# A change to a kernel

A Trainium2 kernel in Tile. Each change is traced through the code before it is run; then its result is given, and at the end why.

## The inputs

From the reference program:

~~~python
D_MODEL = 1024
BATCH = 1
SEQ = 1024
DEPTH = 1
GRID_W = 64
CTX_LEN = 256
N_MIXERS = 2
CONV_WIDTH = 3
GLA_HEADS = 4
GLA_DK_TOT = D_MODEL // 2
GLA_DV_TOT = D_MODEL
GLA_DK = GLA_DK_TOT // GLA_HEADS
GLA_DV = GLA_DV_TOT // GLA_HEADS
GLA_GATE_RANK = 16
GLA_TAU = 16.0
GLA_CHUNK = 64
D_FF = -(-8 * D_MODEL // (3 * 256)) * 256
N_ADA = 6
EPS = 1e-6
kernel_name = "hybrid_conv_gla_diffusion_trunk"
_drawn_inputs = setup_inputs
def setup_inputs(seed: int = 0) -> dict:
    key = jax.random.key(seed)
    ks = jax.random.split(key, 24)
    n_conv = (DEPTH + N_MIXERS - 1) // N_MIXERS
    n_gla = DEPTH // N_MIXERS
    nrm = lambda k, shape, s: jax.random.normal(k, shape, jnp.float32) * s
    d = D_MODEL
    return {
        "x": nrm(ks[0], (BATCH, SEQ, d), 1.0),
        "c": nrm(ks[1], (BATCH, d), 1.0),
        "ctx": nrm(ks[2], (BATCH, CTX_LEN, d), 1.0),
        "c_ctx": nrm(ks[3], (d,), 1.0),
        "ada_w": nrm(ks[4], (DEPTH, d, N_ADA * d), 0.5 * d ** -0.5),
        "ada_b": nrm(ks[5], (DEPTH, N_ADA * d), 0.01),
        "norm1_g": 1.0 + nrm(ks[6], (DEPTH, d), 0.02),
        "norm2_g": 1.0 + nrm(ks[7], (DEPTH, d), 0.02),
        "conv_w_in": nrm(ks[8], (n_conv, d, 3 * d), d ** -0.5),
        "conv_w": nrm(ks[9], (n_conv, CONV_WIDTH, d), CONV_WIDTH ** -0.5),
        "conv_w_out": nrm(ks[10], (n_conv, d, d), d ** -0.5),
        "gla_w_in": nrm(ks[11], (n_gla, d, 2 * GLA_DK_TOT + 2 * GLA_DV_TOT), d ** -0.5),
        "gla_b_r": nrm(ks[12], (n_gla, GLA_DV_TOT), 0.01),
        "gla_w_a1": nrm(ks[13], (n_gla, 2, d, GLA_GATE_RANK), d ** -0.5),
        "gla_w_a2": nrm(ks[14], (n_gla, 2, GLA_GATE_RANK, GLA_DK_TOT), GLA_GATE_RANK ** -0.5),
        "gla_b_a": nrm(ks[15], (n_gla, 2, GLA_DK_TOT), 0.01),
        "gla_norm_g": 1.0 + nrm(ks[16], (n_gla, GLA_DV), 0.02),
        "gla_w_out": nrm(ks[17], (n_gla, GLA_DV_TOT, d), GLA_DV_TOT ** -0.5),
        "ffn_w_in": nrm(ks[18], (DEPTH, d, 2 * D_FF), d ** -0.5),
        "ffn_w_out": nrm(ks[19], (DEPTH, D_FF, d), D_FF ** -0.5),
        "final_g": 1.0 + nrm(ks[20], (d,), 0.02),
    }
def setup_inputs(seed=0):
    import zlib
    import numpy as np
    out = dict(_drawn_inputs(seed))
    spreads = {}
    factors = {'ada_b': 3.418, 'norm1_g': 4.455, 'norm2_g': 34.029, 'final_g': 8.688}
    for name, (base, spread) in spreads.items():
        noise = np.random.default_rng([zlib.crc32(name.encode()), seed]).standard_normal(out[name].shape)
        drawn = base * np.exp(spread * noise) if base else spread * noise
        out[name] = __import__('jax').numpy.asarray(drawn.astype(out[name].dtype))
    for name, factor in factors.items():
        out[name] = (out[name] * factor).astype(out[name].dtype)
    return out
~~~

## The kernel

This version passes the check below. Parts that the changes do not touch are left out, as marked.

~~~python
import itertools
from contextlib import ExitStack, nullcontext
import concourse.bass as bass
import concourse.tile as tile
from concourse import mybir
from concourse.masks import make_identity
from concourse._compat import with_exitstack
F32 = mybir.dt.float32
F32R = mybir.dt.float32r
AF = mybir.ActivationFunctionType
ALU = mybir.AluOpType
ENG = mybir.EngineType
P = 128
H = 512
GRID_W = 64
EPS = 1e-6
TERMS = ((0, 0), (0, 1), (1, 0))
@with_exitstack
def trunk_kernel(ctx: ExitStack, tc: tile.TileContext, x, c, ada_w, ada_b, norm1_g, norm2_g,
# ... lines 20 to 22 left out
    T, D = x.shape
    KD = D // P
    KH = KD // 2
    NT = T // P
    TH = H // P
    FF = ffn_w_out.shape[1]
    NF = FF // P
    FH = NF // 2
# ... lines 31 to 34 left out
    sb = ctx.enter_context(tc.tile_pool(name="sb", bufs=1))
    dram = ctx.enter_context(tc.tile_pool(name="dram", bufs=1, space=bass.MemoryType.DRAM))
    psp = ctx.enter_context(tc.tile_pool(name="psp", bufs=8, space=bass.MemoryType.PSUM))
    def f(ap):
        return ap.bitcast(F32)
    def t_s(name, shape, dt=F32):
        return sb.tile(shape, dt, name=name, tag="s", bufs=32)
    def t_sr(name, shape):
        return t_s(name, shape, F32R)
    def t_wop(name, shape):
        return sb.tile(shape, F32R, name=name, tag="wop", bufs=8)
    def t_wraw(name, shape):
        return sb.tile(shape, F32, name=name, tag="wraw", bufs=5)
    def t4(name, shape=None):
        return sb.tile(shape or [P, D], F32, name=name, tag="t4", bufs=3)
    def t2(name, shape=None):
        return sb.tile(shape or [P, H], F32, name=name, tag="t2", bufs=6)
    def tiny(name):
        return sb.tile([P, 1], F32, name=name, tag="tiny", bufs=8)
    def bank(name):
        return psp.tile([P, H], F32, name=name, tag="ps")
    def sub(o, a, b):
        return nc.vector.tensor_tensor(o, a, b, op=ALU.subtract)
    def add(o, a, b):
        return nc.vector.tensor_tensor(o, a, b, op=ALU.add)
    def mul(o, a, b):
        return nc.vector.tensor_tensor(o, a, b, op=ALU.mult)
    def split(hi, lo, raw):
        nc.scalar.copy(hi, raw)
        sub(lo, raw, f(hi))
# ... lines 65 to 82 left out
        ps = bank(f"{name}_ps")
# ... lines 84 to 94 left out
        for _ in range(n):
# ... lines 96 to 112 left out
        ps = bank("cols_ps")
# ... lines 114 to 158 left out
    class AdaRow:
# ... lines 160 to 173 left out
        def sums(self, n):
# ... lines 175 to 177 left out
            elif n == 2:
                acc = self.acc = t2(f"{self.name}_acc", [P, self.nj, self.w]) if self.paired else r0
                add(acc, r0, r1)
                low, high = slice(0, P // 2), slice(P // 2, P)
# ... lines 182 to 245 left out
    QUARTER = {(0, 0): "11", (0, 1): "12", (1, 0): "21", (1, 1): "22"}
    A = {}
    def a_tiles(name, kp):
        A[name, kp] = [t_sr(f"A{name}{s}{kp}", [P, 2, H]) for s in "hl"]
        return A[name, kp]
    def operand(name, kp, raw):
        split(*a_tiles(name, kp), raw)
# ... lines 253 to 278 left out
    def h_of(k, h):
        hi, lo = A[QUARTER[h, k // KH], k % KH // 2]
        return hi[:, k % 2, :], lo[:, k % 2, :]
    def modulate1(k, h, vector=False):
        o, by, plus = xT[h][k // 2][:, k % 2, :], scale1[:, k:k + 1], shift1[:, k:k + 1]
# ... lines 284 to 289 left out
    def modulate1_both(k, raw=None):
        o, by, plus = xT[0][k // 2][:, k % 2, :], scale1[:, k:k + 1], shift1[:, k:k + 1]
        nc.scalar.activation(h_of(k, 0)[0], o, AF.Identity, scale=by, bias=plus)
        nc.vector.tensor_scalar(o if raw is None else raw, o, by, plus, op0=ALU.mult, op1=ALU.add)
    def low1(k, h):
        hi, lo = h_of(k, h)
# ... lines 296 to 300 left out
    for kp in range(2):
# ... lines 302 to 316 left out
    def term0(k, pair, terms=range(3)):
        if pair not in xbank:
            xbank[pair] = bank("x%d_%d" % pair)
        for i in terms:
            wi, hi = TERMS[i]
# ... lines 322 to 334 left out
        (i, j), ps = pair, xbank.pop(pair)
# ... lines 336 to 346 left out
    class First:
# ... lines 348 to 353 left out
        def weights(self, half):
            self.w = [t_wop("wf%s%d_%d_%d" % ((s, half) + self.pair), [P, KH, P]) for s in "hl"]
            split(*self.w, self.raw[:, half * KH:(half + 1) * KH, :])
        def products(self, half):
            if half == 0:
                xbank[self.pair] = bank("x%d_%d" % self.pair)
            for k in range(KH):
                for i, (wi, hi) in enumerate(TERMS):
                    nc.tensor.matmul(xbank[self.pair], lhsT=self.w[wi][:, k, :], rhs=h_of(half * KH + k, 0)[hi],
                                     start=(half == 0 and k == 0 and i == 0), stop=(half == 1 and k == KH - 1 and i == 2),
                                     skip_group_check=True)
            if half == 0:
                save_p1(self.pair, t2("p1_%d_%d" % self.pair))
            else:
                first_done(self.pair)
    vd = dram.tile([KD, P, T], F32, name="vd")
    class Mixes:
        PLAN = (("P5", "S1"), ("P6", "S2"), ("P7", "S3"), ("P4", "22"), ("P3", "S4"))
        SUMS = {"P5": ("11", "12", "11"), "P6": ("11", "22", "11"), "P7": ("12", "22", "12"), "P4": ("21", "21", "11")}
# ... lines 373 to 386 left out
        def sum(self, pname):
            b = self.raw
            if pname in self.SUMS:
                o, x, y = self.SUMS[pname]
                sub(b[o], b[x], b[y])
        def split(self, pname):
            w = self.w[pname] = [t_wop(f"B{pname}{s}_m{self.n}", [P, KH, 2 * P]) for s in "hl"]
            split(*w, self.raw[self.SUMS[pname][0] if pname in self.SUMS else "22"])
        def product(self, q, a):
# ... lines 396 to 398 left out
            for k in range(KH):
                for n, (wi, hi) in enumerate(TERMS):
                    nc.tensor.matmul(self.ps[a], lhsT=self.w[pname][wi][:, k, a * P:(a + 1) * P],
                                     rhs=A[aname, k // 2][hi][:, k % 2, :],
                                     start=(q == 0 and k == 0 and n == 0), stop=(k == KH - 1 and n == 2),
                                     skip_group_check=q > 0)
        def after(self, q, a):
            (i, j), ps = self.pairs[a], self.ps[a]
            if q == 0:
                if a == 0:
                    self.z5 = [None] * 2
                self.z5[a] = t2(f"z5_{self.n}_{a}")
                nc.scalar.copy(self.z5[a], ps)
                nc.scalar.copy(ps, self.p1[:, a])
                if j == 2:
                    for n in range(2):
                        mixed[i, n] = t_s(f"u{i}_{n}", [P, 2, H])
                    nc.sync.dma_start(mixed[i, 0][:, 0, :], aside[len(PAIRS) + i])
            elif q == 1:
                add(self.p1[:, a], ps, self.z5[a])
            elif q == 2:
# ... lines 420 to 422 left out
                else:
                    add(self.z5[a], ps, self.z5[a])
                    mul(to, to, self.z5[a])
            elif q == 3:
                self.put(mixed[i, 0][:, 1, :], ps, j)
                nc.scalar.copy(ps, self.p1[:, a])
# ... lines 429 to 433 left out
        def put(self, to, ps, j):
            if j == 2:
                nc.scalar.copy(to, ps)
            else:
                mul(to, ps, to)
    class Convolution:
        def __init__(self, i):
            self.i, self.cv = i, {}
        def load(self):
            self.gate = t2(f"gate11_{self.i}")
            nc.sync.dma_start(self.gate, aside[len(PAIRS) + KH + self.i])
        def step(self, n, k):
            i = self.i
            ct = i + n * KH
            cw = [cwc[:, t * KD + ct:t * KD + ct + 1] for t in range(3)]
            u = mixed[i, n].rearrange("p h (r w) -> p (h r) w", w=GRID_W)
            if k == 0:
                self.cv[n] = t_s(f"cv{i}_{n}", [P, 2, H])
                nc.scalar.mul(self.cv[n], mixed[i, n], cw[1])
                return
            cv = self.cv[n].rearrange("p h (r w) -> p (h r) w", w=GRID_W)
            o, src, by = (cv[:, :, 1:], u[:, :, :-1], cw[0]) if k == 1 else (cv[:, :, :-1], u[:, :, 1:], cw[2])
            nc.vector.scalar_tensor_tensor(o, src, by, o, op0=ALU.mult, op1=ALU.add)
            if k == 2:
                mixed[i, n] = self.cv[n]
                if n == 0:
                    mul(self.cv[0][:, 0, :], self.cv[0][:, 0, :], self.gate)
    class Pair:
        PLAN = {"P1": ("X", "11"), "P6": ("X", "S2"), "P7": ("X", "S3"), "P4": ("X", "22"), "P2": ("Y", "12"),
                "P5": ("Z", "S1"), "P3": ("Z", "S4")}
        def __init__(self, name, columns, where=t_wraw):
            self.name, self.w, self.banks, self.raw, self.done = name, {}, {}, [], []
            for j, src in enumerate(columns):
# ... lines 467 to 489 stand in the diff
                if first:
                    self.banks[into] = bank(f"{into}_{self.name}")
# ... lines 492 to 497 stand in the diff
                                                  stop=(kp == 1 and kk == 1 and i == 2),
                                                  skip_group_check=not first)
                self.last_mm = mm.ins
                self.done.append(name)
                self.after(name, ps)
        def after(self, name, ps):
            if name == "P1":
                self.e = t4(f"e_{self.name}")
                self.p1, self.u2 = self.e[:, :H], self.e[:, H:]
                nc.scalar.copy(self.p1, ps)
            elif name == "P6":
                nc.scalar.copy(self.u2, ps)
            elif name == "P7":
                self.u3 = t2(f"u3_{self.name}")
                nc.scalar.copy(self.u3, ps)
                if "Z" in self.banks:
                    self.c22(self.banks["Z"], self.u3)
            elif name == "P5" and "P7" in self.done:
                self.c22(ps, self.u3)
            elif name == "P2":
                self.c11(ps, self.p1)
            elif name == "P4":
                self.c21(ps)
            elif name == "P3":
# ... lines 522 to 525 left out
    def in_turn(pairs, count, between=None):
        prev, pairs = None, itertools.islice(pairs, count)
        for p in itertools.chain(pairs, [None]):
            started = p is not None and "X" in p.banks
            if p is not None:
                if started and "P6" not in p.w:
                    p.weights()
                p.products("P6" if started else "P1")
            if prev is not None:
                prev.products("P4", "P3")
                if between:
                    between(prev)
            if p is not None:
                count -= 1
                if "P6" not in p.w:
                    p.weights()
                for name in ("P2", "P6", "P5", "P7") if count else ("P6", "P2", "P7", "P5"):
                    if name not in p.done:
                        p.products(name)
            prev = p
    def operands(raw):
        s1 = [t_wraw(f"S1_{kp}", [P, 2, H]) for kp in range(2)]
        for kp in range(2):
            add(s1[kp], raw[1][kp], raw[1][kp + 2])
            operand("S1", kp, s1[kp])
        yield
        for kp in range(2):
            sub(s1[kp], s1[kp], raw[0][kp])
            operand("S2", kp, s1[kp])
        yield
        for kp in range(2):
            sub(raw[1][kp], raw[0][kp], raw[1][kp])
            operand("S3", kp, raw[1][kp])
        yield
        for kp in range(2):
            sub(raw[0][kp + 2], raw[0][kp + 2], s1[kp])
            operand("S4", kp, raw[0][kp + 2])
        yield
    g_rows = [dram.tile([1, 1, D], F32, name=f"g{n}_row") for n in (1, 2)]
    rows3 = dram.tile([1, 2, D], F32, name="rows3")
    pieces = [(2, 1, 0, H), (2, 1, H, H)] + [(3, 2, d0, 2 * P) for d0 in range(0, D, 2 * P)]
    pending = []
    def start_piece(p, tile):
        with tc.issue_after(p.last_load):
            a = AdaRow(*pieces.pop(0))
# ... lines 571 to 573 left out
        pending.append(a)
    x1d = dram.tile([T, D], F32, name="x1d")
    x1_ss = cst.tile([P, 2 * NT], F32, name="x1_ss")
    h2 = [[None] * KH, [None] * KH]
    xr = {}
    def h2_pair(t):
        h, ts = t // TH, slice((t % TH) * P, (t % TH + 2) * P)
        for g in range(KH):
            ps = bank(f"x1T{t}_{g}")
            for i in range(2):
                for n in range(2):
                    k = 2 * g + i
                    nc.tensor.transpose(ps[:, (2 * i + n) * P:(2 * i + n + 1) * P], xr[t + n][:, k * P:(k + 1) * P], ident)
            if t % TH == 0:
                h2[h][g] = t_s(f"h2_{g}_{h}", [P, 2, H])
            for i in range(2):
                k = 2 * g + i
                o, src = h2[h][g][:, i, ts], ps[:, 2 * i * P:2 * (i + 1) * P]
                if i:
                    nc.scalar.activation(o, src, AF.Identity, scale=scale2[:, k:k + 1], bias=shift2[:, k:k + 1])
                else:
                    nc.vector.tensor_scalar(o, src, scale2[:, k:k + 1], shift2[:, k:k + 1], op0=ALU.mult, op1=ALU.add)
    def columns2():
        rows = t2("rows3s")[:2 * KD, :P]
        nc.gpsimd.dma_start(rows, rows3.rearrange("o j (k p) -> (o j k) p", p=P))
        ps = bank("cols3")
        nc.tensor.transpose(ps[:, :2 * KD], rows, ident[:2 * KD, :2 * KD])
        add(shift2, ps[:, :KD], ab[:, 3 * KD:4 * KD])
        add(scale2, ps[:, KD:2 * KD], ab1[:, 4 * KD:5 * KD])
        mul(scale2, scale2, g2c)
    order = [ft for i in range(FH) for ft in (i, i + FH)]
    class Gate(Pair):
# ... lines 606 to 613 stand in the diff
            self.sa = t2(f"sa_{self.ft}")
            add(self.sa, ps, p1)
            nc.scalar.activation(self.sa, self.sa, AF.Silu)
        def c21(self, ps):
            self.sc = t2(f"sc_{self.ft}")
            nc.scalar.activation(self.sc, ps, AF.Silu)
        def c22(self, ps, u3):
            add(u3, ps, u3)
        def c12(self, ps, u2):
            add(u2, ps, u2)
        def finish(self):
# ... lines 625 to 630 stand in the diff
        ada[0].load()
        ada[0].load()
        load0(0)
        more = []
        def next_loads(k):
            if k < KD:
                ada.append(Ada(k, (5, 6, 7) if k == 1 else ()))
                ada[k].load()
                ada[k].load()
                load0(k)
            elif k == KD:
                xs.extend(Tokens(TH + i) for i in range(TH))
            elif k == KD + 1:
# ... lines 644 to 646 left out
            elif k == KD + 2:
# ... lines 648 to 658 left out
        for i in range(TH):
# ... lines 660 to 672 left out
            xs[i].copies(*(range(KH) if i < TH - 2 else range(2) if i < TH - 1 else (0,)))
# ... lines 674 to 676 left out
        ada[0].total("sum")
# ... lines 678 to 680 left out
        ada_ps.append(bank("ada_ps"))
# ... lines 682 to 782 left out
        def sum_of(name, kp):
            r11, r12, r21, r22 = xT[0][kp], xT[0][kp + 2], xT[1][kp], xT[1][kp + 2]
# ... lines 785 to 787 left out
            elif name == "S2":
                sub(s1[kp], s1[kp], r11)
            elif name == "S3":
                sub(r21, r11, r21)
            elif name == "S4":
                sub(r12, r12, s1[kp])
        def split_of(name, kp):
            operand(name, kp, {"S1": s1[kp], "S2": s1[kp], "S3": xT[1][kp], "S4": xT[0][kp + 2], "22": xT[1][kp + 2]}[name])
        ms = [Mixes(n) for n in range(6)]
        xs[TH + 2].scale()
        more[1].weights(0)
        copied(TH)
        more[0].products(0)
        more[2].weights(0)
# ... lines 802 to 804 left out
        more[1].products(0)
        xs[TH + 3].scale()
        more[3].weights(0)
# ... lines 808 to 810 left out
        more[2].products(0)
        more[4].weights(0)
# ... lines 813 to 816 left out
        more[3].products(0)
        more[0].weights(1)
        sum_of("S1", 0)
        more[4].products(0)
# ... lines 821 to 823 left out
        for n in range(2):
            for name in ("11", "12"):
                ms[n].load(name, t_s)
        more[1].weights(1)
        split_of("S1", 0)
        more[0].products(1)
        more[2].weights(1)
        sum_of("S1", 1)
        more[1].products(1)
        more[3].weights(1)
        split_of("S1", 1)
        ms[0].sum("P5")
        for n in range(2):
            for name in ("22", "21"):
                ms[n].load(name)
            ms[n].load("p1")
        more[4].weights(1)
        more[2].products(1)
        ms[0].split("P5")
        ms[1].sum("P5")
        more[3].products(1)
        ms[1].split("P5")
        sum_of("S2", 0)
        more[4].products(1)
        nc.scalar.copy(halves_r, halves)
        conv = [Convolution(i) for i in range(KH)]
        rows = [AdaRow(*p) for p in pieces]
# ... lines 851 to 857 stand in the diff
        for n in range(2, 6):
            for q, p in enumerate(("P5", "P6", "P7", "P4", "P3")):
                at[10 * n + 2 * q - 6] = (n, p)
        before = ("S2", 0)
        def sum_item(i):
            if i in at:
                (sum_of if isinstance(at[i][0], str) else lambda n, p: ms[n].sum(p))(*at[i])
        def split_item(i):
            item = at.get(i, ("S2", 0) if i < 0 else None)
            if item is None:
                return
            if item[0] == "22":
                split_of("22", 0)
                split_of("22", 1)
            elif isinstance(item[0], str):
                split_of(*item)
            else:
                ms[item[0]].split(item[1])
        def also(t, *units):
            ahead[t][1].extend(units)
        def loads(t, *units):
            ahead[t][0].extend(units)
# ... lines 880 to 885 left out
        for i, at6 in enumerate((((17, 17, 22), (19, 19, 21)), ((30, 30, 32), (28, 28, 31)),
                                 ((37, 41, 42), (44, 46, 49)), ((50, 51, 52), (53, 54, 55)))):
            loads(at6[0][0] - 2, conv[i].load)
            for n in range(2):
                for k, t in enumerate(at6[n]):
                    also(t, lambda i=i, n=n, k=k: conv[i].step(n, k))
# ... lines 892 to 897 left out
        for r, (at_load, at_scale, at_sum) in enumerate(ROWS):
            for k in range(4):
                loads(at_load[k], lambda r=r, k=k: rows[r].load(t_s if k or r in (0, 3) else t4))
                also(at_scale[k], lambda r=r, k=k: rows[r].scale(k))
                also(at_sum[k], lambda r=r, k=k: rows[r].sums(k))
            if r == 1:
                loads(at_sum[3] - 3, rows[r].load_bias)
                also(at_sum[3] + 2, lambda r=r: rows[r].row(g_rows[0], True))
            elif r in (3, 4):
                also(at_sum[3] + 2, lambda r=r: rows[r].row(rows3))
        wr, wop, vop = {}, {}, {}
        quarter = conv_w_out.rearrange("(n i p) d -> i p n d", n=2, p=P)
        def w_load(name, where):
            dh, kh = int(name[0]) - 1, int(name[1]) - 1
            for kp in range(2):
                wr[name, kp] = where[kp](f"wo{name}_{kp}", [P, 2, H])
                nc.sync.dma_start(wr[name, kp], quarter[2 * kh + kp][:, :, dh * H:(dh + 1) * H])
        def w_scale(name, kp):
            d0 = (int(name[0]) - 1) * H
            mul(wr[name, kp], wr[name, kp], g1[:, None, d0:d0 + H].broadcast_to([P, 2, H]))
        def w_high(pname, name, kp):
            wop[pname, kp] = [t_sr(f"wo{s}_{pname}_{kp}", [P, 2, H]) for s in "hl"]
            nc.scalar.copy(wop[pname, kp][0], wr[name, kp])
        def w_low(pname, name, kp):
            hi, lo = wop[pname, kp]
            sub(lo, wr[name, kp], f(hi))
        def w_sum(o, x, y, kp, op=sub):
            op(wr[o, kp], wr[x, kp], wr[y, kp])
        vr = {}
        def v_load(h):
            for kp in range(2):
                o = t_s(f"v1{h}_{kp}", [P, 2, H])
# ... lines 930 to 935 left out
        def v_high(pname, name, kp):
            vop[pname, kp] = [t_wop(f"v{s}_{pname}_{kp}", [P, 2, H]) for s in "hl"]
            for n, raw in v_parts(name, kp):
                nc.scalar.copy(vop[pname, kp][0][:, n, :], raw)
        def v_low(pname, name, kp):
            hi, lo = vop[pname, kp]
            for n, raw in v_parts(name, kp):
                sub(lo[:, n, :], raw, f(hi)[:, n, :])
        def v_sum(o, x, y, kp):
            ps = [v_parts(name, kp) for name in (o, x, y)]
            for n in range(2) if any(len(p) > 1 for p in ps) else (slice(0, 2),):
                sub(*[p[0][1][:, n, :] if len(p) == 1 else p[n][1] for p in ps])
        YPLAN = {"P1": "X", "P2": "Y", "P5": "Z", "P6": "X", "P7": "X", "P4": "X", "P3": "Z"}
        ybank, x1a, x1b, ss, rstd = {}, {}, {}, {}, {}
        L, R = slice(0, H), slice(H, D)
        def y_product(pname, j, between=None):
            into = YPLAN[pname]
            first = pname in ("P1", "P2", "P5", "P3")
# ... lines 954 to 962 stand in the diff
                                         start=first and kp == 0 and n == 0 and i == 0, stop=kp == 1 and n == 1 and i == 2,
                                         skip_group_check=not first)
        def square(t, x1, cols):
            junk = t2(f"sq{t}")
            i = 2 * t + (cols is R)
            ss[t, cols.start] = x1_ss[:, i:i + 1]
            nc.scalar.activation(junk, x1[:, cols], AF.Square, accum_out=ss[t, cols.start])
        def mean_half(t, cols):
            s = ss[t, cols.start]
            nc.scalar.activation(s, s, AF.Identity, scale=1.0 / D, bias=eps)
        def normed(t, x1, last, first):
# ... lines 974 to 982 stand in the diff
            if pname == "P1":
                x1a[j], x1b[j] = [t_s(f"x1_{t}", [P, D]) for t in (a, b)]
                nc.scalar.copy(x1a[j][:, L], ps)
                nc.gpsimd.dma_start(x1a[j][:, L], x[a * P:(a + 1) * P, L], accum_op=ALU.add)
                nc.sync.dma_start(x1a[j][:, R], x[a * P:(a + 1) * P, R])
            elif pname == "P2":
                add(x1a[j][:, L], ps, x1a[j][:, L])
                square(a, x1a[j], L)
                mean_half(a, L)
            elif pname == "P5":
                nc.scalar.copy(x1b[j][:, R], ps)
            elif pname == "P6":
                add(x1b[j][:, L], ps, x1b[j][:, R])
                nc.gpsimd.dma_start(x1b[j], x[b * P:(b + 1) * P, :], accum_op=ALU.add)
            elif pname == "P7":
                add(x1b[j][:, R], ps, x1b[j][:, R])
                square(b, x1b[j], R)
                mean_half(b, R)
            elif pname == "P4":
                add(x1a[j][:, R], ps, x1a[j][:, R])
                square(a, x1a[j], R)
                normed(a, x1a[j], R, L)
            else:
                add(x1b[j][:, L], ps, x1b[j][:, L])
                square(b, x1b[j], L)
                normed(b, x1b[j], L, R)
        g1 = t_wraw("g1", [P, D])
        s_of = [None] * 2
        def w_new(kp):
            wr["S", kp] = t_s(f"wS_{kp}", [P, 2, H])
            w_sum("S", "21", "22", kp, add)
        UNITS = {"c": w_scale, "wh": w_high, "wl": w_low, "vh": v_high, "vl": v_low, "ws": w_sum, "vs": v_sum,
                 "n": w_new, "w": w_load, "v": v_load}
        def at_step(t, *units):
            for u in units:
                (loads if u[0] in ("w", "v") else also)(t, lambda u=u: UNITS[u[0]](*u[1:]))
        Y0 = 60
        loads(50, lambda: nc.gpsimd.dma_start(g1, g_rows[0][0].broadcast_to([P, D])))
        at_step(51, ("w", "11", (t_wraw, t_wraw)))
        at_step(52, ("v", 0))
        at_step(54, ("w", "21", (t_wraw, t_wraw)))
        at_step(54, ("v", 1))
        at_step(56, ("w", "12", (t_s, t_s)))
        at_step(58, ("w", "22", (t4, t4)))
        at_step(54, ("c", "11", 0), ("wh", "P1", "11", 0))
        at_step(55, ("c", "11", 1), ("wh", "P1", "11", 1))
        at_step(56, ("wl", "P1", "11", 0), ("vh", "P1", "11", 0))
        at_step(57, ("wl", "P1", "11", 1), ("vh", "P1", "11", 1))
        at_step(58, ("vl", "P1", "11", 0), ("c", "12", 0), ("wh", "P2", "12", 0))
        at_step(59, ("vl", "P1", "11", 1), ("c", "12", 1), ("wh", "P2", "12", 1))
        also(Y0, lambda: rows[5].row(rows3))
        at_step(Y0, ("wl", "P2", "12", 0), ("vh", "P2", "21", 0), ("wl", "P2", "12", 1), ("vh", "P2", "21", 1))
        at_step(Y0 + 1, ("c", "21", 0), ("vl", "P2", "21", 0), ("c", "22", 0))
        at_step(Y0 + 2, ("vl", "P2", "21", 1), ("c", "21", 1), ("c", "22", 1))
        at_step(Y0 + 3, ("n", 0), ("wh", "P5", "S", 0), ("vs", "11", "12", "11", 0))
        at_step(Y0 + 4, ("vh", "P5", "11", 0), ("n", 1), ("wh", "P5", "S", 1), ("wl", "P5", "S", 0))
        at_step(Y0 + 5, ("vs", "11", "12", "11", 1), ("vh", "P5", "11", 1), ("vl", "P5", "11", 0))
        at_step(Y0 + 6, ("wl", "P5", "S", 1), ("vl", "P5", "11", 1))
        at_step(Y0 + 7, ("ws", "S", "S", "11", 0), ("wh", "P6", "S", 0), ("vs", "11", "22", "11", 0))
        at_step(Y0 + 8, ("vh", "P6", "11", 0), ("wl", "P6", "S", 0), ("vs", "11", "22", "11", 1))
        at_step(Y0 + 9, ("vh", "P6", "11", 1), ("ws", "S", "S", "11", 1), ("wh", "P6", "S", 1), ("vl", "P6", "11", 0))
        at_step(Y0 + 10, ("vl", "P6", "11", 1), ("wl", "P6", "S", 1))
        at_step(Y0 + 11, ("vs", "12", "22", "12", 0), ("ws", "11", "11", "21", 0), ("wh", "P7", "11", 0))
        at_step(Y0 + 12, ("vh", "P7", "12", 0), ("vs", "12", "22", "12", 1), ("wl", "P7", "11", 0))
        at_step(Y0 + 13, ("vh", "P7", "12", 1), ("vl", "P7", "12", 0), ("ws", "11", "11", "21", 1), ("wh", "P7", "11", 1))
        at_step(Y0 + 14, ("vl", "P7", "12", 1), ("wl", "P7", "11", 1))
        at_step(Y0 + 15, ("vs", "21", "21", "11", 0), ("vs", "21", "21", "11", 1), ("wh", "P4", "22", 0))
        at_step(Y0 + 16, ("vh", "P4", "21", 0), ("wh", "P4", "22", 1), ("wl", "P4", "22", 0))
        at_step(Y0 + 17, ("vh", "P4", "21", 1), ("vl", "P4", "21", 0), ("wl", "P4", "22", 1))
        at_step(Y0 + 18, ("vl", "P4", "21", 1), ("ws", "12", "12", "S", 0), ("wh", "P3", "12", 0))
        at_step(Y0 + 19, ("ws", "12", "12", "S", 1), ("wh", "P3", "12", 1), ("wl", "P3", "12", 0))
        at_step(Y0 + 20, ("vh", "P3", "22", 0), ("wl", "P3", "12", 1))
        at_step(Y0 + 21, ("vh", "P3", "22", 1), ("vl", "P3", "22", 0))
        at_step(Y0 + 22, ("vl", "P3", "22", 1))
        also(Y0 + 10, columns2)
# ... lines 1058 to 1152 stand in the diff
        if pending:
            with tc.issue_after(p.last_mm):
                if any(pending[0].fold(g_rows[1]) for _ in range(2)):
                    pending.pop()
        elif pieces:
            start_piece(p, t_wraw)
    queued = []
    def load(o, src):
        with tc.issue_after(queued[-1]) if queued else nullcontext():
            queued.append(nc.sync.dma_start(o, src).ins)
    ksteps = [(k, min(2, FH - k)) for k in range(0, FH, 2)]
    wq = {"11": (0, 0), "12": (0, 1), "21": (1, 0), "22": (1, 1)}
    tchain, raw11 = {}, {}
    def wsource(pname, k, n):
        def part(name, where=t_wraw):
            o = where(f"w3_{pname}_{name}_{k}", [P, 2, H])
            kh, nh = wq[name]
            r0 = (kh * FH + k) * P
            load(o[:, :n], ffn_w_out[r0:r0 + n * P, nh * H:(nh + 1) * H].rearrange("(k p) n -> p k n", p=P))
            return o[:, :n]
        if pname == "P1":
            raw11[k] = part("11")
            return raw11[k]
        if pname == "P2":
            o = part("21")
            sub(tchain[k], o, tchain[k])
            return o
        if pname == "P3":
            return part("22")
        if pname == "P7":
            o = part("22")
            sub(o, o, part("12"))
            return o
        if pname == "T1":
            tchain[k] = part("12", t_s)
            sub(tchain[k], tchain[k], raw11.pop(k))
        elif pname == "P6":
            sub(tchain[k], part("22"), tchain[k])
        return tchain[k]
    PRODUCTS = {"P1": "11", "P5": "S1", "P6": "S2", "P2": "12", "P7": "S3", "P3": "S4", "P4": "22"}
    def weights3(pname, k, n):
        wr = wsource(pname, k, n)
        wt = t_sr if pname == "P4" and k >= 8 else t_wop
        hi, lo = [wt(f"w3{s}_{pname}_{k}", [P, 2, H])[:, :n] for s in "hl"]
        nc.scalar.copy(hi, wr)
        return hi, lo, wr
    def tokens3(pname, k, n):
        hi, lo = [t_sr(f"a3{s}_{pname}_{k}", [P, 2, H])[:, :n] for s in "hl"]
        load(f(lo), ad[PRODUCTS[pname]][k:k + n].rearrange("k p t -> p k t"))
        nc.scalar.copy(hi, f(lo))
        return hi, lo, f(lo)
    def low3(hi, lo, raw):
        return sub(lo, raw, f(hi))
# ... lines 1206 to 1212 stand in the diff
        for k, n in ksteps[:2]:
            early[k] = tokens3("P1", k, n), weights3("P1", k, n)
            for operand3 in early[k]:
                low3(*operand3)
    in_turn(itertools.chain(three[2:], map(later_gate, order[3:])), NF - 2, between_gates)
    top, bot = [None] * TH, [None] * TH
    L, R = slice(0, H), slice(H, D)
    def x1_part(t, name, cols, tile):
        x1 = tile(f"{name}{t}", [P, cols.stop - cols.start])
        load(x1, x1d[t * P:(t + 1) * P, cols])
        return x1
    def residual_part(t, z, to, x1, cols):
        mul(to, z, g2[:, cols])
        add(to, to, x1)
        i = 2 * t + (cols is R)
        nc.scalar.activation(x1, to, AF.Square, accum_out=parts[:, i:i + 1])
    parts = cst.tile([P, 2 * NT], F32, name="parts")
    x1b = [None] * TH
    def top_left(t):
        zl = top[t][:, L]
        residual_part(t, zl, zl, x1_part(t, "x1l", L, t2), L)
        mul(zl, zl, fg[:, L])
# ... lines 1235 to 1243 left out
    def rsqrt(s, name, q):
        r = tiny(f"{name}_r")
        nc.vector.reciprocal(r, q)
        nc.vector.scalar_tensor_tensor(q, r, s, q, op0=ALU.mult, op1=ALU.add)
        nc.vector.reciprocal(r, q)
        return r
    def epilogue(pname, t, z):
        if pname == "P1":
            top[t] = t_s(f"top{t}", [P, D])
            nc.scalar.copy(top[t][:, L], z)
        elif pname == "P5":
            bot[t] = t_s(f"bot{t}", [P, D])
            nc.scalar.copy(bot[t][:, R], z)
        elif pname == "P6":
            nc.scalar.copy(top[t][:, R], z)
        elif pname == "P2":
# ... lines 1260 to 1263 left out
        elif pname == "P7":
            nc.scalar.copy(bot[t][:, L], z)
            x1 = x1b[t] = x1_part(t + TH, "x1", slice(0, D), t_s)
            zr = bot[t][:, R]
            add(zr, bot[t][:, L], zr)
            residual_part(t + TH, zr, zr, x1[:, R], R)
            mul(zr, zr, fg[:, R])
            if t >= 2:
                top_left(t)
        elif pname == "P3":
# ... lines 1274 to 1290 left out
    class LastTile:
        CUT, SCALED = H // 2, H + H // 4
# ... lines 1293 to 1300 left out
        def split_x1(self):
            c = self.columns(1)
            x1 = sb.tile([P, 2, H - self.CUT], F32R, name="zl_x1", tag="wraw", bufs=5)
# ... lines 1304 to 1307 left out
        def weights(self, hi, lo, scaled):
            c = self.columns(1)
            split(hi[:, :, c], lo[:, :, c], scaled)
# ... lines 1311 to 1314 left out
        def half(self, i):
            c = self.columns(i)
            t, z, x1, zf = self.t, self.zs[i][:, c], x1b[self.t][:, c], bot[self.t][:, c]
# ... lines 1318 to 1351 left out
    for pname in PRODUCTS:
# ... lines 1353 to 1357 left out
        ops, prepared = [], set(early)
        final = pname == "P4"
        def low(k):
            for operand3 in ops[k // 2]:
                ins = low3(*operand3)
            if final:
                scaled_weights(k, ops[k // 2][1][2])
            return ins
# ... lines 1366 to 1424 left out
def kernel(**inputs):
# ... lines 1426 to 1432 left out
    for name in _INS:
        a = _np.ascontiguousarray(inputs[name])
        arrays[f"in_{name}_dram"] = a
        args.append(nc.dram_tensor(f"in_{name}_dram", a.shape, _mybir.dt.from_np(a.dtype), kind="ExternalInput").ap())
    for i, (shape, dtype) in enumerate(_OUTS):
        dt = _mybir.dt.from_np(_np.dtype(dtype))
        args.append(nc.dram_tensor(f"out_{i}_dram", shape, dt, kind="ExternalOutput").ap())
# ... lines 1440 to 1444 left out
~~~

## The check

Each version is built for the chip and then run in the instruction-level simulator with its race detector on. The run must end, and the outputs must be finite and agree with the reference within bounds. A version can fail by a data race, a semaphore race, a deadlock, NaN or inf, wrong values, a read of memory that it has not written, or a refusal by the build. The simulator fills memory that was never written with NaN and refuses most reads of bytes that still belong to an earlier tile. Tile gives a tile its slot at its first write; tiles of one tag take their slots in the order in which the code first writes them, while other ready work may be reordered; a deadlock over slots is found when the kernel is built. The race detector takes semaphore waits and drains, with what follows from them, as order. Queue order serves between TensorE's matmuls and transposes, except in the row-tile case below; on another engine it does not order a compute instruction's write after an earlier compute instruction's read, whatever the distance. It also counts as data races, when nothing orders them, two engines on one PSUM bank and 32-partition quadrant, reads included; two matmuls from different row tiles of one tiling mode into one bank and quadrant; and two Pool instructions in which different Q7 cores both read or both write the same 16 partitions, the cores being counted from each operand's start partition. A wait on an engine's compute instruction covers its earlier compute instructions. Most reads of SBUF or PSUM bytes last written under another tensor's name are refused, padding included.

## Change 1, to the kernel above

~~~diff
--- before.py
+++ after.py
@@ -467,23 +467,34 @@
                 raw = where(f"wr_{name}_{j}", [P, KD, P])
                 self.last_load = nc.sync.dma_start(raw, src.rearrange("(k p) n -> p k n", p=P)).ins
                 self.raw.append(raw)
-        def first(self, pname):
-            self.weight(pname, self.raw[0][:, KH:, :] if pname == "P2" else self.raw[0][:, :KH, :])
-        def weight(self, pname, raw, tile=t_wop):
+            self.quarters = {f"{k + 1}{n + 1}": raw[:, k * KH:(k + 1) * KH, :] for n, raw in enumerate(self.raw)
+                             for k in range(2)}
+        RAW = {"P1": "11", "P2": "21", "P5": "11", "P3": "22", "P6": "22", "P7": "12", "P4": "21"}
+        SUMS = {"P5": ("12", "11"), "P7": ("22", "12"), "P6": ("22", "11"), "P4": ("21", "22")}
+        def sum(self, pname):
+            b = self.quarters
+            sub(b[self.RAW[pname]], *[b[q] for q in self.SUMS[pname]])
+        def high(self, pname, tile=t_wop):
             w = self.w[pname] = tile(f"B{pname}_{self.name}", [P, 2, KH, P])
-            split(w[:, 0], w[:, 1], raw)
-        def weights(self, tile=t_wop):
-            (b11, b21), (b12, b22) = [(raw[:, :KH, :], raw[:, KH:, :]) for raw in self.raw]
-            sub(b11, b12, b11)
-            self.weight("P5", b11, tile)
-            self.weight("P3", b22)
-            sub(b12, b22, b12)
-            sub(b22, b22, b11)
-            self.weight("P6", b22, tile)
-            self.weight("P7", b12, tile)
-            sub(b21, b21, b22)
-            self.weight("P4", b21, tile)
-        def products(self, *names):
+            nc.scalar.copy(w[:, 0], self.quarters[self.RAW[pname]])
+        def low(self, pname):
+            w = self.w[pname]
+            sub(w[:, 1], self.quarters[self.RAW[pname]], f(w[:, 0]))
+        def weight(self, pname):
+            self.high(pname)
+            self.low(pname)
+        def weights(self):
+            if "P5" not in self.w:
+                self.sum("P5")
+                self.weight("P5")
+            self.weight("P3")
+            self.sum("P7")
+            self.sum("P6")
+            self.weight("P6")
+            self.weight("P7")
+            self.sum("P4")
+            self.weight("P4")
+        def products(self, *names, between=None):
             for name in names:
                 into, aname = self.PLAN[name]
                 first = into not in self.banks
@@ -492,6 +503,8 @@
                 ps, w = self.banks[into], self.w[name]
                 for kp in range(2):
                     for kk in range(2):
+                        if kp and kk and between:
+                            between()
                         for i, (wi, hi) in enumerate(TERMS):
                             mm = nc.tensor.matmul(ps, lhsT=w[:, wi, 2 * kp + kk, :], rhs=A[aname, kp][hi][:, kk, :],
                                                   start=(first and kp == 0 and kk == 0 and i == 0),
@@ -606,8 +619,8 @@
         def __init__(self, ft, where=t_wraw):
             self.ft = ft
             super().__init__(f"f{ft}", [ffn_w_in[:, j * FF + ft * P:j * FF + (ft + 1) * P] for j in range(2)], where)
-        def weights(self, tile=t_wop):
-            super().weights(tile)
+        def weights(self):
+            super().weights()
             if self.ft == order[-1]:
                 start_output()
         def c11(self, ps, p1):
@@ -625,6 +638,32 @@
             at = self.at = t_s(f"a_{self.ft}", [P, 2, H])
             mul(at[:, 1, :], self.u3, self.sc)
             mul(at[:, 0, :], self.u2, self.sa)
+    ad = {n: dram.tile([FH, P, H], F32, name=f"ad_{n}") for n in ("11", "12", "22", "S1", "S2", "S3", "S4")}
+    acts = {}
+    sums_left = []
+    def spill(p):
+        i = p.ft % FH
+        acts[p.ft] = p.at
+        if p.ft < FH:
+            nc.gpsimd.dma_start(ad["11"][i], p.at[:, 0, :])
+            return
+        nc.gpsimd.dma_start(ad["12"][i], p.at[:, 0, :])
+        nc.gpsimd.dma_start(ad["22"][i], p.at[:, 1, :])
+        if i == FH - 1:
+            sums_left.append(i)
+        else:
+            spill_sums(i)
+    def spill_sums(i):
+        a, at = acts.pop(i), acts.pop(i + FH)
+        sx, sy = t_s(f"asx_{i}", [P, 2, H]), t_s(f"asy_{i}", [P, 2, H])
+        add(sx[:, 0, :], a[:, 1, :], at[:, 1, :])
+        sub(sx[:, 1, :], sx[:, 0, :], a[:, 0, :])
+        sub(sy[:, 0, :], a[:, 0, :], a[:, 1, :])
+        sub(sy[:, 1, :], at[:, 0, :], sx[:, 1, :])
+        nc.gpsimd.dma_start(ad["S1"][i], sx[:, 0, :])
+        nc.gpsimd.dma_start(ad["S2"][i], sx[:, 1, :])
+        nc.gpsimd.dma_start(ad["S3"][i], sy[:, 0, :])
+        nc.gpsimd.dma_start(ad["S4"][i], sy[:, 1, :])
     with in_order(ENG.SP, ENG.DVE, ENG.Activation, ENG.PE):
         xs = [Tokens(t) for t in range(TH)]
         ada = [Ada(0, (0, 1, 6, 7))]
@@ -851,7 +890,7 @@
         for r in (1, 3):
             rows[r].first, rows[r].paired, rows[r - 1].paired = rows[r - 1], True, True
         del pieces[:]
-        ahead = [([], []) for _ in range(90)]
+        ahead = [([], []) for _ in range(120)]
         items = [("S2", 1), (0, "P6"), (1, "P6"), ("S3", 0), ("S3", 1), (0, "P7"), (1, "P7"), ("22", 0), (0, "P4"),
                  ("S4", 0), ("S4", 1), (1, "P4"), (0, "P3"), (1, "P3")]
         at = dict(zip(range(len(items)), items))
@@ -954,9 +993,9 @@
             if first:
                 ybank[into, j] = bank(f"y{into}_{j}")
             for kp in range(2):
-                if kp and between:
-                    between()
                 for n in range(2):
+                    if kp and n and between:
+                        between()
                     for i, (vi, wi) in enumerate(TERMS):
                         nc.tensor.matmul(ybank[into, j], lhsT=vop[pname, kp][vi][:, n, j * P:(j + 1) * P],
                                          rhs=wop[pname, kp][wi][:, n, :],
@@ -974,9 +1013,12 @@
             r = rstd_of(ss[t, last.start], f"x1_{t}", ss[t, first.start])
             nc.gpsimd.dma_start(x1d[t * P:(t + 1) * P, :], x1)
             rstd[t] = r
-        def scaled_x1(t, x1):
+        def scaled_x1(t, x1, vector):
             xr[t] = (t4 if t < TH else t_s)(f"xr{t}", [P, D])
-            nc.scalar.mul(xr[t], x1, rstd[t])
+            if vector:
+                nc.vector.tensor_scalar(xr[t], x1, rstd[t], None, op0=ALU.mult)
+            else:
+                nc.scalar.mul(xr[t], x1, rstd[t])
         def y_after(pname, j):
             ps = ybank[YPLAN[pname], j]
             a, b = j, j + TH
@@ -1058,95 +1100,78 @@
         gates = []
         for n, t in ((0, 13), (1, 14), (2, 20)):
             loads(Y0 + t, lambda n=n: gates.append(Gate(order[n], t_s if n == 2 else t_wraw)))
-        for n, t in ((0, 23), (1, 24)):
-            also(Y0 + t, lambda n=n: gates[n].first("P1"))
-        for n, t in ((0, 25), (1, 26)):
-            also(Y0 + t, lambda n=n: gates[n].first("P2"))
+        s2 = [None] * 2
+        def h_sum(name, kp):
+            r11, r12, r21, r22 = h2[0][kp], h2[0][kp + 2], h2[1][kp], h2[1][kp + 2]
+            if name == "S1":
+                s2[kp] = t_s(f"S1_{kp}f", [P, 2, H])
+                add(s2[kp], r21, r22)
+            elif name == "S2":
+                sub(s2[kp], s2[kp], r11)
+            elif name == "S3":
+                sub(r21, r11, r21)
+            else:
+                sub(r12, r12, s2[kp])
+        def h_raw(name, kp):
+            return {"11": h2[0][kp], "12": h2[0][kp + 2], "22": h2[1][kp + 2], "S1": s2[kp], "S2": s2[kp],
+                    "S3": h2[1][kp], "S4": h2[0][kp + 2]}[name]
+        def h_high(name, kp):
+            nc.scalar.copy(a_tiles(name, kp)[0], h_raw(name, kp))
+        def h_low(name, kp):
+            hi, lo = A[name, kp]
+            sub(lo, h_raw(name, kp), f(hi))
+        UNITS.update({"gs": lambda n, p: gates[n].sum(p), "gh": lambda n, p, *tile: gates[n].high(p, *tile),
+                      "gl": lambda n, p: gates[n].low(p), "hs": h_sum, "hh": h_high, "hl": h_low,
+                      "x": lambda t, vector=False: scaled_x1(t, (x1b if t >= TH else x1a)[t % TH], vector), "m": h2_pair})
+        F0 = Y0 + 28
         for j in range(TH):
-            also(Y0 + 22 + j, lambda j=j: scaled_x1(j, x1a[j]))
-            if j < 2:
-                also(Y0 + 26 + j, lambda j=j: scaled_x1(j + TH, x1b[j]))
-        mid = {24: lambda: h2_pair(0), 26: lambda: h2_pair(2)}
-        also(Y0 + 27, lambda: operand("11", 0, h2[0][0]), lambda: operand("11", 1, h2[0][1]))
+            at_step(Y0 + 22 + j, ("x", j, True))
+        at_step(Y0 + 23, ("gh", 0, "P1"), ("gh", 1, "P1"), ("gl", 0, "P1"))
+        at_step(Y0 + 24, ("gl", 1, "P1"))
+        mid = {Y0 + 23: ("m", 0), Y0 + 25: ("m", 2), F0: ("m", 4), F0 + 1: ("m", 6)}
+        at_step(Y0 + 26, ("gh", 0, "P2"), ("hh", "11", 0), ("hh", "11", 1), ("gl", 0, "P2"), ("hl", "11", 0))
+        at_step(Y0 + 27, ("x", 4), ("hl", "11", 1), ("hh", "12", 0), ("x", 5), ("hl", "12", 0))
+        at_step(F0, ("hh", "12", 1), ("gh", 2, "P1"), ("gh", 1, "P2"), ("hl", "12", 1), ("gl", 2, "P1"), ("x", 6), ("gl", 1, "P2"))
+        at_step(F0 + 1, ("x", 7), ("gh", 2, "P2"), ("gl", 2, "P2"))
+        at_step(F0 + 2, ("gs", 0, "P5"), ("gh", 0, "P5", t_sr), ("gs", 1, "P5"), ("gl", 0, "P5"))
+        at_step(F0 + 3, ("hs", "S1", 0), ("hh", "S1", 0), ("hs", "S1", 1), ("hh", "S1", 1))
+        at_step(F0 + 4, ("gh", 1, "P5", t_sr), ("hl", "S1", 0), ("hl", "S1", 1))
+        at_step(F0 + 5, ("gl", 1, "P5"), ("gh", 0, "P3", t_sr), ("gs", 2, "P5"), ("gh", 2, "P5", t_sr), ("gl", 0, "P3"))
+        at_step(F0 + 6, ("gl", 2, "P5"), ("hs", "S2", 0), ("hh", "S2", 0), ("gs", 0, "P7"), ("gs", 0, "P6"), ("gh", 0, "P6", t_sr))
+        at_step(F0 + 7, ("hs", "S2", 1), ("hh", "S2", 1), ("hl", "S2", 0), ("gh", 1, "P3", t_sr), ("gl", 0, "P6"))
+        at_step(F0 + 8, ("gl", 1, "P3"), ("hl", "S2", 1), ("gs", 1, "P7"), ("gs", 1, "P6"), ("gh", 1, "P6", t_sr))
+        at_step(F0 + 9, ("gl", 1, "P6"), ("hs", "S3", 0), ("hh", "S3", 0), ("gh", 0, "P7", t_sr))
+        at_step(F0 + 10, ("hs", "S3", 1), ("hh", "S3", 1), ("gl", 0, "P7"), ("hl", "S3", 0), ("gh", 1, "P7", t_sr))
+        at_step(F0 + 11, ("hl", "S3", 1), ("hh", "22", 0), ("gl", 1, "P7"), ("gs", 0, "P4"), ("gh", 0, "P4", t_sr))
+        at_step(F0 + 12, ("hh", "22", 1), ("hl", "22", 0), ("gl", 0, "P4"), ("gs", 1, "P4"), ("gh", 1, "P4", t_sr))
+        at_step(F0 + 13, ("hl", "22", 1), ("hs", "S4", 0), ("hh", "S4", 0), ("gl", 1, "P4"))
+        at_step(F0 + 14, ("hs", "S4", 1), ("hh", "S4", 1), ("hl", "S4", 0))
+        at_step(F0 + 15, ("hl", "S4", 1))
+        FSTEPS = [(n, p) for p in ("P1", "P2", "P5") for n in range(3)] + [(n, p) for p in ("P6", "P7", "P4", "P3") for n in range(2)]
         YORDER = ("P1", "P2", "P5", "P6", "P7", "P4", "P3")
         order5 = [(n, q) for q in range(5) for n in range(2)] + [(n, q) for n in range(2, 6) for q in range(5)]
-        for t in range(Y0 + 28):
+        for t in range(F0 + len(FSTEPS)):
             for unit in ahead[t][0]:
                 unit()
             sum_item(t)
             split_item(t - 1)
             for unit in ahead[t][1]:
                 unit()
+            between = (lambda t=t: UNITS[mid[t][0]](*mid[t][1:])) if t in mid else None
             if t < Y0:
                 n, q = order5[t // 2]
                 ms[n].product(q, t % 2)
                 ms[n].after(q, t % 2)
+            elif t < F0:
+                pname, j = YORDER[(t - Y0) // TH], (t - Y0) % TH
+                y_product(pname, j, between)
+                y_after(pname, j)
             else:
-                pname, j = YORDER[(t - Y0) // TH], (t - Y0) % TH
-                y_product(pname, j, mid.get(t - Y0))
-                y_after(pname, j)
-    for j in range(2, TH):
-        scaled_x1(j + TH, x1b[j])
-    ad = {n: dram.tile([FH, P, H], F32, name=f"ad_{n}") for n in ("11", "12", "22", "S1", "S2", "S3", "S4")}
-    acts = {}
-    sums_left = []
-    def spill(p):
-        i = p.ft % FH
-        acts[p.ft] = p.at
-        if p.ft < FH:
-            nc.gpsimd.dma_start(ad["11"][i], p.at[:, 0, :])
-            return
-        nc.gpsimd.dma_start(ad["12"][i], p.at[:, 0, :])
-        nc.gpsimd.dma_start(ad["22"][i], p.at[:, 1, :])
-        if i == FH - 1:
-            sums_left.append(i)
-        else:
-            spill_sums(i)
-    def spill_sums(i):
-        a, at = acts.pop(i), acts.pop(i + FH)
-        sx, sy = t_s(f"asx_{i}", [P, 2, H]), t_s(f"asy_{i}", [P, 2, H])
-        add(sx[:, 0, :], a[:, 1, :], at[:, 1, :])
-        sub(sx[:, 1, :], sx[:, 0, :], a[:, 0, :])
-        sub(sy[:, 0, :], a[:, 0, :], a[:, 1, :])
-        sub(sy[:, 1, :], at[:, 0, :], sx[:, 1, :])
-        nc.gpsimd.dma_start(ad["S1"][i], sx[:, 0, :])
-        nc.gpsimd.dma_start(ad["S2"][i], sx[:, 1, :])
-        nc.gpsimd.dma_start(ad["S3"][i], sy[:, 0, :])
-        nc.gpsimd.dma_start(ad["S4"][i], sy[:, 1, :])
+                n, pname = FSTEPS[t - F0]
+                gates[n].products(pname, between=between)
+                if pname == "P3":
+                    spill(gates[n])
     two, three = gates[:2], gates
-    for pname in ("P1", "P2"):
-        three[2].first(pname)
-    for p in two:
-        p.products("P1")
-    for kp in range(2):
-        operand("12", kp, h2[0][kp + 2])
-    three[2].products("P1")
-    h2_pair(TH)
-    two[0].products("P2")
-    h2_pair(TH + 2)
-    for p in three[1:]:
-        p.products("P2")
-    for p in two:
-        p.weights(t_sr)
-    three[2].weights()
-    ops = operands(h2)
-    next(ops)
-    for p in three:
-        p.products("P5")
-    next(ops)
-    for p in two:
-        p.products("P6")
-    next(ops)
-    for p in two:
-        p.products("P7")
-    for kp in range(2):
-        operand("22", kp, h2[1][kp + 2])
-    for p in two:
-        p.products("P4")
-    next(ops)
-    for p in two:
-        p.products("P3")
-        spill(p)
     pieces += [(5, 1, 0, H), (5, 1, H, H)]
     def between_gates(p):
         spill(p)
@@ -1206,7 +1231,7 @@
     def later_gate(ft):
         p = Gate(ft)
         for pname in ("P1", "P2"):
-            p.first(pname)
+            p.weight(pname)
         return p
     early = {}
     def start_output():
~~~

### Trace

1. The diff in order.
 - Pair: `quarters`, `RAW`, `SUMS`, `sum`, `high`, `low` and `weight` replace `first` and the old `weights(tile)`. `products` gains `between`.
 - Gate: `weights` loses its argument. `spill` and `spill_sums` move earlier.
 - `ahead` grows from 90 to 120 lists. `y_product` calls `between` later.
 - `scaled_x1` may run on DVE.
 - The opening of the gates moves into the stepped region. S1 of h2 moves from tag "wraw" to tag "s" (`s2[kp] = t_s(...)`). The P5, P3, P6, P7 and P4 weights of gates 0 and 1, and P5 of gate 2, use `t_sr` (tag "s", bufs=32).
 - `later_gate` uses `weight`.

2. Are the in-place quarter sums right? With `f"{k + 1}{n + 1}"`, 11 and 21 are halves of raw[0], and 12 and 22 are halves of raw[1]. `SUMS` gives 11=12-11, 12=22-12, 22=22-11, 21=21-22, as before. In the steps, `("gl", 0, "P1")` (Y0+23) and `("gl", 2, "P1")` (F0) precede `("gs", 0, "P5")` (F0+2) and `("gs", 2, "P5")` (F0+5). P3's raw 22 has its low taken at F0+5 before gs P6 at F0+6. For gate 1, `("gl", 1, "P3")` stands before `("gs", 1, "P6")` in F0+8. The values hold.

3. Are the x and h2 reads preceded by writes? rstd[j] is made by P4 at Y0+20+j and used at Y0+22+j. rstd[4+j] is made at Y0+24+j and used at Y0+27, Y0+27, F0 and F0+1. The transposes at Y0+23, Y0+25, F0 and F0+1 each find both xr tiles. `h_raw("12", 1)` at F0 reads h2[0][3], finished at Y0+25. All are written first.

4. `nc.vector.tensor_scalar(xr[t], x1, rstd[t], None, op0=ALU.mult)` has SBUF operands and a [P,1] scalar, which suits DVE. `between` in `products` fires once, at kp=1 and kk=1. The transposes go to other banks than the open group, so its bits are not cleared.

5. Does `in_turn` agree with gate 2? It has P1, P2 and P5 done, so "P6" is missing from w. `weights()` skips P5 and makes the others, then P6, P7, P4 and P3 follow. This closes on `if "P5" not in self.w`.

6. Do the slots of tag "s" suffice? Every A tile made here is read again by the later gates through `A[aname, kp]`, so none is released in the stepped part. Each name costs 4 slots (hi and lo, two kp).
 After F0+1: h2 8, gate 2's raw 2 (`t_s if n == 2`), A11 4, A12 4, making 18. The x1 and xr tiles are finished.
 - F0+2: BP5_0, 19.
 - F0+3: s2 twice and S1 hi twice, 23.
 - F0+4: BP5_1 and S1 lo twice, 26.
 - F0+5: BP3_0 and BP5_2, 28.
 - F0+6: S2 hi 0 and BP6_0, 30. Product (0,P5) frees one, 29.
 - F0+7: S2 hi 1, S2 lo 0 and BP3_1, 32. Product (1,P5) frees one, 31.

7. F0+8 writes S2 lo 1 (32) and BP6_1 (33). Is this a deadlock? No: product (2,P5) on PE needs only BP5_2 and S1, both already written. PE runs it while ACT waits, and BP6_1 takes the slot of BP5_2. So 33 in code order is not by itself fatal. The test must be whether the releasing instruction depends on the waiting write.

8. F0+9: `("hs", "S3", 0)` is the last reader of h2[0][0], so its slot goes to S3 hi 0. BP7_0 waits for BP6_0, which product (0,P6) releases. That product has S2 and BP6_0 complete. The count is 32.

9. F0+10, in order: hs S3 1 frees h2[0][1], which S3 hi 1 takes (32). S3 lo 0 waits for product (1,P6) to free BP6_1. Its low was taken at F0+9, so it runs (32). `hl S3 0` is the last reader of h2[1][0], so that slot is free (31), and BP7_1 takes it (32).

10. F0+11 begins `("hl", "S3", 1)`, the first write of S3 lo 1. The live tiles are:
 - A11, A12, S1, S2: 16
 - S3 hi 0, hi 1, lo 0: 3
 - h2[0][2], h2[0][3], h2[1][1], h2[1][2], h2[1][3]: 5
 - s2: 2
 - gate 2 raw: 2
 - BP3_0, BP3_1: 2
 - BP7_0, BP7_1: 2

 The sum is 32, and bufs is 32. A 33rd is asked for.

11. Who could release one?
 - BP7_0: product (0,P7). For kp=1, TERMS (0,1) reads `A["S3", 1][1]`, the very tile that waits. BP7_1 needs the same tile.
 - BP3: products at F0+15 and F0+16, behind P7 on PE.
 - h2[1][1]: its last reader is the waiting `sub` itself.
 - h2[1][2] and h2[1][3]: released by hl "22" at F0+12 and F0+13, later on DVE, with tiles of the same tag written later.
 - h2[0][2], h2[0][3] and s2: read by S4 at F0+13 and F0+14.
 - Gate 2's raw: read in `weights()` within `in_turn`.
 - A11 to S2: read by later gates.

 No release is independent of the write, which is a cycle.

12. Could another order avoid it? BP7_1's first write stands at F0+10, before S3 lo 1 in code, and first writes of one tag keep code order. `in_order(ENG.SP, ENG.DVE, ENG.Activation, ENG.PE)` also fixes the engines. The body of `in_order` is left out, but the tag order alone holds this point.

13. Comparison with the old block. After P6 it held A 16, h2 8, BP7 2 and BP4 2, making 28. Its S1 lay in "wraw", P3 lay in "wop", and gate 2's raw had been consumed by `three[2].weights()`. S3 therefore fitted. The new one carries s2, BP3 and the raw pair, six more, against two fewer BP4. The difference explains the full pool.

14. Remaining places: spill reads `p.at` only after P3's finish, and the DRAM tiles are declared earlier than used. `ahead` of 120 covers F0+16 = 104. These are sound.

15. Weighing: arithmetic, reads and banks close. The slot cycle at F0+11 is certain from the printed tags and is met when the kernel is built. The forecast is a deadlock over tag "s", on the first write of the low part of S3, kp 1.

Verdict before the run: it deadlocks (chance of passing: 6 in 100).

### Result

The version deadlocked.

~~~text
DeadlockException: Deadlock detected!
Tile A22l1_3479 (needed by I-3501, InstTensorTensor from kernel.py::57) is waiting for a slot of tag 's' of pool 'sb' (bufs=32); all of that tag's slots are held by A11h0_3097, A11h1_3100, A11l0_3098, A11l1_3101, A12h0_3129, A12h1_3156, A12l0_3130, A12l1_3157, A22h0_3456, A22h1_3478, A22l0_3457, AS1h0_3285, AS1h1_3290, AS1l0_3286, AS1l1_3291, AS2h0_3354, AS2h1_3375, AS2l0_3355, AS2l1_3376, AS3h0_3416, AS3h1_3435, AS3l0_3417, AS3l1_3436, BP3_f0_3330, BP3_f11_3379, BP4_f0_3461, BP4_f11_3484, S1_0f_3283, S1_1f_3288, h2_2_0_2998, h2_3_0_3006, h2_3_1_3207.
Tile e_f12_3653 (needed by I-3654, InstTensorCopy from kernel.py::520) is waiting for a slot of tag 't4' of pool 'sb' (bufs=3); all of that tag's slots are held by e_f0_3213, e_f11_3261, e_f1_3281.
Tile Z_f12_3750 (needed by I-3751, InstMatmult from kernel.py::509) is waiting for a slot of tag 'ps' of pool 'psp' (bufs=8); all of that tag's slots are held by X_f0_3168, X_f11_3220, X_f12_3640, X_f1_3268, Y_f12_3721, Z_f0_3361, Z_f11_3382, Z_f1_3401.
Tile BP2_f2_3785 (needed by I-3786, InstTensorCopy from kernel.py::479) is waiting for a slot of tag 'wop' of pool 'sb' (bufs=8); all of that tag's slots are held by BP1_f2_3782, BP3_f12_3706, BP3_f1_3587, BP4_f12_3718, BP4_f1_3599, BP5_f12_3703, BP6_f12_3711, BP7_f12_3714.
Tile wr_f3_0_4057 (needed by I-4058, InstDMACopy from kernel.py::468) is waiting for a slot of tag 'wraw' of pool 'sb' (bufs=5); all of that tag's slots are held by wr_f11_0_2751, wr_f13_0_3923, wr_f13_1_3925, wr_f2_0_3778, wr_f2_1_3780.
If the tiles on a line above must be live at the same time, raise bufs= for their tag or give some of them another tag.
  line 1465, in kernel: with _tile.TileContext(nc) as tc:
~~~

## Trying a fix

`A22l1`, the low part of operand 22 written by `("hl", "22", 1)` at F0+13, finds tag "s" full: 23 A tiles, `BP3_f0`, `BP3_f11`, `BP4_f0`, `BP4_f11`, two S1 raws and `h2_2_0`, `h2_3_0`, `h2_3_1`, 32 in all. Both P4 products need `A22l1`; the P3 products stand behind S4; `h2_3_1` is read by the waiting subtraction; the other raws wait for S4. Step 11 stopped two steps early: gate f1's raw pair is absent, released by later weights that ran ahead. Passing `t_sr` to the long-lived P3 weights sets it off. A repair must supply one slot. Returning both P3 weights to "wop", where they lay before, supplies two; its gate weights up to P2 are consumed by then.

~~~diff
--- before.py
+++ after.py
@@ -1137,7 +1137,7 @@
         at_step(F0 + 3, ("hs", "S1", 0), ("hh", "S1", 0), ("hs", "S1", 1), ("hh", "S1", 1))
         at_step(F0 + 4, ("gh", 1, "P5", t_sr), ("hl", "S1", 0), ("hl", "S1", 1))
-        at_step(F0 + 5, ("gl", 1, "P5"), ("gh", 0, "P3", t_sr), ("gs", 2, "P5"), ("gh", 2, "P5", t_sr), ("gl", 0, "P3"))
+        at_step(F0 + 5, ("gl", 1, "P5"), ("gh", 0, "P3"), ("gs", 2, "P5"), ("gh", 2, "P5", t_sr), ("gl", 0, "P3"))
         at_step(F0 + 6, ("gl", 2, "P5"), ("hs", "S2", 0), ("hh", "S2", 0), ("gs", 0, "P7"), ("gs", 0, "P6"), ("gh", 0, "P6", t_sr))
-        at_step(F0 + 7, ("hs", "S2", 1), ("hh", "S2", 1), ("hl", "S2", 0), ("gh", 1, "P3", t_sr), ("gl", 0, "P6"))
+        at_step(F0 + 7, ("hs", "S2", 1), ("hh", "S2", 1), ("hl", "S2", 0), ("gh", 1, "P3"), ("gl", 0, "P6"))
         at_step(F0 + 8, ("gl", 1, "P3"), ("hl", "S2", 1), ("gs", 1, "P7"), ("gs", 1, "P6"), ("gh", 1, "P6", t_sr))
         at_step(F0 + 9, ("gl", 1, "P6"), ("hs", "S3", 0), ("hh", "S3", 0), ("gh", 0, "P7", t_sr))
~~~

At the point of the message tag "s" now holds 30, and `A22l1` makes 31. S4 then replaces the raws and P4 weights it retires, so the count stays within 32. In "wop" the two P3 weights and the four that gate f1 makes in `weights()` take 6 of 8, so the f1 raw pair can still be released ahead. That release is needed, and is the main risk, beside a fault hidden behind the deadlock. Chance of passing: 80 in 100.

The patched version passed the check.

The run confirms that two slots back in "s" let the build finish; the patched version was not run on a chip. The patch cures the fault for the check and gives up only the place of the two P3 weights in "s". "consumed by then" is false at F0+5: `BP2_f1` is read by the product after that step's units. "the raws and P4 weights it retires" is loose: the P4 products, not S4, release the P4 weights. "the other raws wait for S4" rests on left-out lines: the S4 subtraction of kp 0 works in place and needs no slot, so what can hold it, and with it `S1_0f`, is the DVE order that `in_order` sets, whose body is not printed. No run tested either changed line alone, nor whether one slot suffices.

## Why change 1 failed

The rule comes from the code and the message: a tile waits at its first write until a slot of its tag is released, and the build fails when every release can come only after the waiting write, whether by data, by the order of the tag or by a fixed engine order. Here `bufs=32` of tag "s" is the limit.

Before the change S1 of h2 lay in `t_wraw`, and `self.weight("P3", b22)` took the default `t_wop`. The P6, P7 and P4 weights of the first two gates were already `t_sr`, so the new tenants that the message lists are `s2[kp] = t_s(...)` and the P3 weights.

On a chip. The build stops while the instructions are being ordered, so no program exists and nothing reaches a chip.

The trace in hindsight. The forecast was right, and the cause is the one reached: too many long-lived tiles in tag "s". The refused tile is wrong.

Step 11: "No release is independent of the write" is false. Gate 2's raw pair can go, because its `weights()` reads nothing that waits. The message lists neither raw tile in "s" but has `BP4_f1_3599` in "wop". That leaves 30, and `AS3l1_3436` got its slot.

Step 12: "also fixes the engines" does not cover `in_turn`, which stands outside the block. "the tag order alone holds this point" is false too: releasing the raw pair lets S3 lo 1 be written with the tag order unchanged.

Step 15: "The slot cycle at F0+11 is certain" is false for the same reason, and "on the first write of the low part of S3, kp 1" should be the low part of 22, kp 1, two steps later.

Step 13: "The difference explains the full pool" is false as far as it counts the raw pair, which had left "s" when the build stopped.

The patched version bears out that the two P3 weights overfilled the tag. It does not tell the two refused tiles apart; the message does. Steps 6 to 10 recount correctly in code order.

To carry over. When a change moves tiles into a tag that already holds long-lived operands, count live tiles at each first write and ask of every holder which read releases it, including reads by ready work that stands later in the code, and what order holds that read back.
